# A change to a kernel

A Trainium2 kernel in raw Bass. Each change is traced through the code before it is run; then its result is given, and at the end why.

## The inputs

From the reference program:

~~~python
D_MODEL = 1024
BATCH = 1
SEQ = 512
DEPTH = 1
N_META = 16
FOURIER_GROUPS = 4
FOURIER_GROUP_DIM = 128
FOURIER_WIDTH = FOURIER_GROUPS * FOURIER_GROUP_DIM
CONV_HEADS = 8
CONV_HEAD_DIM = 64
CONV_WIDTH = CONV_HEADS * CONV_HEAD_DIM
CONV_TAPS = 3
N_BRANCHES = 2
D_FF = 2816
RMS_EPS = 1e-6
IN_COLS = FOURIER_WIDTH + 3 * CONV_WIDTH + N_BRANCHES * D_MODEL
DILATED_PATTERNS = ((128, 1), (512, 4), (2048, 16))
N_GROUPS = len(DILATED_PATTERNS)
HEADS_PER_GROUP = 4
N_HEADS_A = N_GROUPS * HEADS_PER_GROUP
HEAD_DIM = 128
QKV_WIDTH = N_HEADS_A * HEAD_DIM
ATTN_OUT = HEADS_PER_GROUP * HEAD_DIM
CONV_DIM = D_MODEL
CONV_WIDTH_2 = 31
FFN_CONV_WIDTH = 3
N_BUCKETS = 32
MAX_DISTANCE = 2048
IN_WIDTH = 3 * QKV_WIDTH + 2 * CONV_DIM + 2 * D_MODEL
LN_EPS = 1e-5
NEG_INF = -1e30
_drawn_inputs = setup_inputs
def setup_inputs(seed=0):
    out = dict(first_inputs(seed))
    for name, value in second_inputs(seed + 1).items():
        if name != "x":
            out[name + "_2"] = value
    return out
def setup_inputs(seed=0):
    import zlib
    import numpy as np
    out = dict(_drawn_inputs(seed))
    spreads = {}
    factors = {'b_gates': 8.0,
     'conv_b_mix': 7.19,
     'g_mix_post': 3.018,
     'g_ffn_pre': 2.872,
     'conv_b_ffn': 5.981,
     'g_ffn_post': 14.79,
     'b_gate_2': 38.48,
     'conv_ln_b_2': 55.926,
     'ffn_conv_b_2': 23.197,
     'rel_bias_2': 3.258,
     'conv_dw_b_2': 31.187,
     'conv_ln_g_2': 23.206,
     'norm_mix_pre_2': 4.672,
     'norm_mix_post_2': 17.342,
     'norm_ffn_pre_2': 4.257,
     'norm_ffn_post_2': 19.8}
    for name, (base, spread) in spreads.items():
        noise = np.random.default_rng([zlib.crc32(name.encode()), seed]).standard_normal(out[name].shape)
        drawn = base * np.exp(spread * noise) if base else spread * noise
        out[name] = __import__('jax').numpy.asarray(drawn.astype(out[name].dtype))
    for name, factor in factors.items():
        out[name] = (out[name] * factor).astype(out[name].dtype)
    return out
~~~

## The kernel

This version passes the check below. Parts that the changes do not touch are left out, as marked.

~~~python
from contextlib import ExitStack
import numpy as np
import concourse.bass as bass
from concourse import mybir
P = 128
D = 1024
KD = D // P
SEQ = 512
N_META = 16
L1 = N_META + SEQ
CUT = 12
N1 = L1 - CUT
# ... lines 13 to 15 left out
D_FF = 2816
KFF = D_FF // P
HALF1 = L1 // 2
ROWS = 89
RT = 3
# ... lines 21 to 23 left out
QB = SEQ // P
TAPS = 31
# ... lines 26 to 30 left out
SCALE = float(P) ** -0.5
PIECE = KD * P
PHASES = (
# ... lines 34 to 40 stand in the diff
for _name, _dc, _dt, _dg in PHASES:
    C0[_name], T0[_name], G0[_name] = _c, _t, _g
    _c, _t, _g = _c + _dc, _t + _dt, _g + _dg
CHUNKS = _c
# ... lines 45 to 51 left out
for _name, _w in VECS:
# ... lines 53 to 55 left out
READY = {}
_n = 0
for _name, _w in (("h1", 8), ("yb", 4), ("yf", 4), ("merged", 8), ("h1f", 16), ("f1", KFF), ("x2", 16), ("h2", 8),
                  ("attn", HEADS), ("silu", 8), ("mixed", 8), ("h2f", 16), ("f2", KFF)):
    _n += _w
# ... lines 61 to 78 stand in the diff
        NTH[_name, _h] = len(NTH) + 1
SPREAD = {}
for _name, _h in NTH:
    if _h != 0:
        SPREAD[_name, _h] = len(SPREAD) + 1
# ... lines 84 to 88 left out
R = 4
# ... lines 90 to 99 left out
    for kind, starts, count in (("v", V_FROM, QB), ("qk", QK_FROM, 2 * NG)):
        for i, first in enumerate(starts):
# ... lines 102 to 109 left out
        5 if head_at(_s, 2) is not None or head_at(_s, 4) is not None or head_at(_s, 5) is not None or _s in (19, 29) else \
# ... lines 111 to 113 left out
assert list(CONV_AT.values()) == list(range(KD))
MEAN_AT = 43
CENTRED_AT = {MEAN_AT - 1: (0, 1), MEAN_AT: (2, 3, 4), MEAN_AT + 1: (5, 6, 7)}
# ... lines 117 to 123 stand in the diff
SLOTS_W = 4
PAIRS_OF = {"u": (0, 3, 1, 0), "up1": (0, 3, 1, 0, 3, 1, 2, 0, 3, 1, 2, 3),
            "glu": (0, 1, 2, 3, 5, 6, 7, 4), "up2": (0, 1, 2, 3, 5, 6, 7, 4, 0, 1, 2, 3)}
# ... lines 127 to 137 left out
def bucket_runs(g):
# ... lines 139 to 141 left out
    for y in range(BIAS_W):
# ... lines 143 to 145 left out
        b = bucket_of(d)
        if runs and runs[-1][0] == b:
            runs[-1][2] = y + 1
# ... lines 149 to 155 stand in the diff
    AX = mybir.AxisListType
    ds = bass.ds
    with ExitStack() as ctx:
        def sem(name):
            return ctx.enter_context(nc.semaphore(name))
        at = [(nc.sbuf_base + 511) // 512 * 512]
        def put(name, shape, dt=F32, offset=None):
            size = int(np.prod(shape[1:])) * 4
            if offset is None:
                offset = at[0]
                at[0] += (size + 31) // 32 * 32
            assert offset + size <= nc.sbuf_usable_end, (name, offset + size)
            return nc.alloc_sbuf_tensor_at(name, list(shape), dt, offset=offset)
        raw_at = at[0]
        raw = put("raw", [P, SLOTS_W, PIECE])
        wlo = put("wlo", [P, SLOTS_W, PIECE], F32R, offset=raw_at)
        whi = put("whi", [P, SLOTS_W, PIECE], F32R)
        x_at = at[0]
        xh = put("xh", [P, KD, L1], F32R)
        xl = put("xl", [P, KD, L1], F32R)
        res = put("res", [P, KD, L1])
        vecs = put("vecs", [P, NV])
        ones = put("ones", [P, P])
        ident = put("ident", [P, P])
        sq = put("sq", [P, 2, L1])
        acc = put("acc", [P, L1])
# ... lines 182 to 186 left out
        small = put("small", [P, 16])
# ... lines 188 to 194 left out
        roots = put("roots", [P, 2, 8])
        big = (at[0] + 511) // 512 * 512
# ... lines 197 to 223 left out
        rel = put("rel", [HEADS, NG, BUCKETS], offset=big + 16 * N1 * 4 - 1024)
        fh = put("fh", [P, KFF, SEQ], F32R, offset=big)
        fl = put("fl", [P, KFF, SEQ], F32R, offset=big + KFF * SEQ * 4)
# ... lines 227 to 232 stand in the diff
        atl = put("atl", [P, HEADS, SEQ], F32R, offset=big + HEADS * SEQ * 4)
        o = big + KD * SEQ * 4
# ... lines 235 to 250 left out
        bias = put("bias", [P, 512], offset=o)
# ... lines 252 to 254 left out
        ps = ctx.enter_context(nc.psum_tensor("ps", [P, 8, 512], F32))
# ... lines 256 to 263 left out
        w_landed = [sem(f"w_landed{s}") for s in range(SLOTS_W)]
        w_hi = sem("w_hi")
        w_split = sem("w_split")
        w_used = sem("w_used")
        tile_read = sem("tile_read")
# ... lines 269 to 271 left out
        operand_ready = sem("operand_ready")
        sq_ready = sem("sq_ready")
        sqp_ready = sem("sqp_ready")
        sqp_used = sem("sqp_used")
        sq_used = sem("sq_used")
        sums_ready = sem("sums_ready")
        root_ready = sem("root_ready")
        inv_ready = sem("inv_ready")
        spread_ready = sem("spread_ready")
# ... lines 281 to 287 stand in the diff
        a_ready = sem("a_ready")
        set_up = sem("set_up")
        vstep = sem("vstep")
# ... lines 291 to 317 left out
        mean_ready = sem("mean_ready")
        centred = sem("centred")
# ... lines 320 to 326 stand in the diff
            return t.rearrange("p (h n) -> p h n", h=2)
        def tile_psum(pair, two):
            return ps[:, 2 * pair:2 * pair + 2, 0:H1] if two else ps[:, pair, :]
        def stat(name, h=None):
            w, blocks = NORMS[name]
            if h is not None:
                return ps[:, STAT + h, 0:w * blocks]
# ... lines 334 to 339 stand in the diff
            return max(i - 1, 0) * P, (i + 1) * P
        def turn_blocks(t):
# ... lines 342 to 358 left out
        def _(sp):
            sp.dma_start(vecs[:, 0:KD], vec_in[:, 0:KD]).then_inc(gain_landed, 16)
            for k in range(KD):
                sp.dma_start(res[:, k, :], x_in[:, k, :]).then_inc(x_landed[k], 16)
                if k % 2 == 0:
                    sp.dma_start(raw[:, k // 2, :], w_in[k // 2]).then_inc(w_landed[k // 2], 16)
            sp.dma_start(vecs[:, KD:], vec_in[:, KD:]).then_inc(vec_landed, 16)
            with sp.Fori(1, CHUNKS // SLOTS_W) as it:
                for s in range(SLOTS_W):
# ... lines 368 to 383 stand in the diff
            pool.memset(ident[:, :], 0.0).then_inc(set_up, 1)
            pool.memset(folded[:, :, :, :], 0.0).then_inc(set_up, 1)
# ... lines 386 to 388 left out
            pool.memset(small[:, 2:3], RMS_EPS).then_inc(set_up, 1)
            pool.memset(small[:, 3:4], LN_EPS).then_inc(set_up, 1)
# ... lines 391 to 394 left out
            pool.dma_start(rel[:, :, :], rel_in).then_inc(rel_landed, 16)
# ... lines 396 to 415 left out
            def load_bias(j):
                for g in range(NG):
                    c0, c1 = ((0, 256), (256, 384), (384, 512))[g]
                    pool.dma_start(
                        bias[:, c0:c1],
                        bass.AP(bias_copies.tensor, (g * HEADS + j) * P * BIAS_W + P - 1,
                                [[BIAS_W - 1, P], [1, c1 - c0]])).then_inc(bias_landed, 16)
            for j in range(HEADS):
                if j:
                    pool.wait_ge(max_ready, 2 * j)
                else:
                    pool.wait_ge(operand_ready, READY["x2"])
                load_bias(j)
                pool.wait_ge(exp_ready, 8 * (j + 1))
                for kind in range(2):
                    pool.dma_start(stats_rows(kind == 0, 2 * SEQ * kind), head_stats[:, 0, 4 * kind:4 * kind + 4, :]) \
                        .then_inc(stats_stored, 16)
                pool.wait_ge(stats_stored, 32 * (j + 1))
# ... lines 434 to 444 stand in the diff
                hi_part, lo_part = operand
                cols = slice(w_at * P, (w_at + 1) * P)
                for n, (w, xx) in enumerate(((whi, hi_part), (whi, lo_part), (wlo, hi_part))):
# ... lines 448 to 452 left out
            def half_passes(bank, at_, slot, w_at, k, operand, span, start, stop):
                hi_part, lo_part = operand
                a, b = span
                cols = slice(w_at * P, (w_at + 1) * P)
# ... lines 457 to 467 left out
            def one_piece_tile(phase, n, s, pair, read, operand, spans, middle=None):
                pe.wait_ge(w_split, n + (C0[phase] + 1))
                pe.wait_ge(tile_read, read + T0[phase])
                product(pair, s, 0, KD, 0, operand, spans, True, True, middle).then_inc(w_used, 1)
# ... lines 472 to 492 left out
            def halved_tiles(phase, norm, steps, operand, spans, banks, free):
                for h in range(2):
                    at = 0
                    for n, kts, k0, t, first, final in steps:
                        if h == 0:
                            pe.wait_ge(w_split, C0[phase] + n + 1)
                        if (h, t) in free:
                            pe.wait_ge(*free[h, t])
# ... lines 501 to 508 stand in the diff
                        if h == 1:
                            last.then_inc(w_used, 1)
                        elif final:
                            last.then_inc(half_done, 1)
            def norm_tiles_by_halves(phase, operand, spans, ready, post, pre, row):
# ... lines 514 to 517 left out
                pe.wait_ge(w_split, C0[phase] + 1)
                pe.wait_ge(half_read, HALF_AT[post] + len(HALF_TILES[post]))
# ... lines 520 to 573 left out
            def out_tiles(phase, post, operand, row, spans, ready):
                rotate = 2 if phase == "out1" else 4
# ... lines 576 to 582 left out
            def down_tiles(dn, post, f_name):
                half2 = [(0, SEQ // 2), (SEQ // 2, SEQ)]
                banks = ((2, 6), (3, 7))
                for m in range(6):
                    for c in range(3):
                        n = 3 * m + c
                        pe.wait_ge(w_split, C0[dn] + n + 1)
                        if c == 0:
                            pe.wait_ge(tile_read, T0[dn] + m - 3)
                        if m == 0:
                            pe.wait_ge(operand_ready, READY[f_name] - KFF + min(KD * (c + 1), KFF))
                        product(m % 4, n % 4, 0, min(KD, KFF - KD * c), KD * c, (fh, fl), [(0, SEQ)],
                                c == 0, c == 2).then_inc(w_used, 1)
                pe.wait_ge(tile_read, T0[dn] + 4)
                for c in range(2):
                    pe.wait_ge(w_split, C0[dn] + 18 + c + 1)
                    for k in range(KD):
                        for h in range(2):
                            last = half_passes(banks[h][0], 0, (18 + c) % 4, k, KD * c + k, (fh, fl), half2[h],
                                               c == 0 and k == 0, False)
                    last.then_inc(w_used, 1)
# ... lines 604 to 614 stand in the diff
                if name in SQP:
                    pe.wait_ge(sqp_used, SQP[name] + KD)
                elif h is None:
                    pe.wait_ge(sq_used, 2 + SQ[name] + KD)
                else:
                    pe.wait_ge(sq_used, 2 + SQ[name] + KD + len(HALF_TILES[name]) * h)
                if h == 0:
                    last = pe.matmul(ps[:, STAT, 0:w * blocks], ones[:, :], acc[:, 0:w * blocks], start=True, stop=True)
                else:
                    for b in range(blocks):
# ... lines 625 to 644 stand in the diff
                pe.wait_ge(inv_ready, SPREAD[name, h])
                for b in range(blocks):
                    bank, at_ = (STAT + h, b * w) if h is not None else \
                        (stat_bank(name), b * w) if blocks == QB else (STAT + b // 3, b % 3 * w)
                    last = pe.matmul(ps[:, bank, at_:at_ + w], roots[0:w, 1, b:b + 1].broadcast_to([w, P]),
                                     ident[0:w, 0:w], start=True, stop=True)
                last.then_inc(spread_ready, 1)
            def half_piece_tiles(phase, piece, slot, tile, pair, operand, spans):
                pe.wait_ge(w_split, piece + (C0[phase] + 1))
                for a in range(2):
                    pe.wait_ge(tile_read, tile + (T0[phase] + a - 3))
                    last = product(pair + a, slot, 4 * a, 4, 0, operand, spans, True, True)
# ... lines 657 to 664 stand in the diff
            row2 = [(0, SEQ)]
            half2 = [(0, SEQ // 2), (SEQ // 2, SEQ)]
            pe.wait_ge(set_up, 9)
            norm_tiles("u", (xh, xl), all1, 0, "pre1", (0, 2, 4))
            def channel_dft(p):
# ... lines 670 to 672 left out
                for r in range(RT):
                    for h in range(2):
# ... lines 675 to 677 left out
                        c0 = 2 * P + half * h
# ... lines 679 to 786 left out
            for n in range(SLOTS):
# ... lines 788 to 799 left out
                kind, i, at = in_slot(n)
# ... lines 801 to 805 left out
            pe.wait_ge(tile_read, T0["attnout"] - 1)
            pe.wait_ge(operand_ready, READY["attn"])
            pe.wait_ge(rstd_ready, 4)
            for n in range(4):
                if n:
                    pe.wait_ge(tile_read, T0["attnout"])
# ... lines 812 to 820 stand in the diff
                slot = n % SLOTS_W
                act.wait_ge(w_landed[slot], turn * 16 + 16 * (C0[phase] // SLOTS_W + n // SLOTS_W + 1))
                act.activation(whi[:, slot, :], raw[:, slot, :], ACT.Copy).then_inc(w_hi, 1)
            def piece_used(phase, n):
                act.wait_ge(w_used, n + (C0[phase] + 1))
            def square(n, src, dst):
                act.wait_ge(sq_used, n + 1)
                act.activation(dst, src, ACT.Square).then_inc(sq_ready, 1)
            def root(name, h=None, eps=2):
                w, blocks = NORMS[name]
                act.wait_ge(sums_ready, NTH[name, h])
                if h == 0:
                    act.activation(first_rstd(name), ps[:, STAT, 0:w * blocks], ACT.Sqrt, bias=small[:, eps:eps + 1],
                                   scale=1.0 / D).then_inc(root_ready, 1)
                    return
                act.activation(roots[0:w, 0, 0:blocks], ps[0:w, stat_bank(name) + (h or 0), SUMS_AT:SUMS_AT + blocks], ACT.Sqrt,
                               bias=small[0:w, eps:eps + 1], scale=1.0 / D).then_inc(root_ready, 1)
            def keep_rstd(name):
                w, blocks = NORMS[name]
# ... lines 840 to 878 left out
            def half_tile(post, t, h, bank, dst, gain):
                tiles = HALF_TILES[post]
                i = tiles.index(t)
                n = SQ[post] + tiles[0] + len(tiles) * h + i
                w, blocks = NORMS[post]
                if h == 0:
                    act.wait_ge(half_done, HALF_AT[post] + i + 1)
                square(n, ps[:, bank, 0:w * blocks], sq[:, n % 2, 0:w * blocks])
                act.activation(dst[:, t, h * w * blocks:(h + 1) * w * blocks], ps[:, bank, 0:w * blocks], ACT.Identity,
                               scale=vec(gain, t)).then_inc(tile_read if h else half_read, 1)
            def cut_by_halves(post, pre, phase, func, gain, a, second_half, dst):
                w = NORMS[post][0] * NORMS[post][1]
                after = REMOVED_AFTER[len(HALF_TILES[post])]
                root(post, 0)
                for h in range(2):
                    for k in range(-1, KD):
                        if k >= 0:
# ... lines 896 to 898 left out
                            act.activation(dst(k)[:, h * w:(h + 1) * w], res[:, k, a + h * w:a + (h + 1) * w],
                                           ACT.Identity, scale=vec(gain, k)).then_inc(x_hi, 1)
# ... lines 901 to 904 left out
                    if h == 0:
                        root(post, 1)
                        w_to_hi(phase, 0, 3)
                squares_of_res(pre, phase, a, a + 2 * w)
                after_squares(pre, phase, func)
# ... lines 910 to 915 stand in the diff
                    for s in range(4):
                        if not isinstance(it, int):
                            w_to_hi(up, it, s + 3)
                        elif s % 2:
                            for n in HI_AHEAD.get(it * 2 + s // 2, ()):
                                w_to_hi(up, 0, n)
                        if s % 2:
                            act.wait_ge(a_ready, it * 2 + (s // 2 + 1 + KFF * (up == "up2")))
                            act.activation(work[:, 1, 0:SEQ], work[:, 0, 0:SEQ], ACT.Gelu_apprx_tanh) \
# ... lines 925 to 936 stand in the diff
                        if c == 2:
                            piece_used(dn, n)
                            square(SQ[post] + m, tile_psum(m % 4, False), sq[:, m % 2, 0:SEQ])
                            act.activation(down[:, m, :], tile_psum(m % 4, False), ACT.Identity, scale=vec(gain, m)) \
                               .then_inc(tile_read, 1)
                        w_to_hi(dn, 0, n + 3)
                w_to_hi(dn, 0, 21)
                w_to_hi(dn, 0, 22)
                half_tile(post, 6, 0, 2, down, gain)
                w_to_hi(dn, 0, 23)
# ... lines 947 to 954 stand in the diff
                    square(SQ[post] + n, tile_psum(n % 2, True), halves(sq[:, n % 2, 0:N1]))
                    act.activation(halves(mix[:, n, :]), tile_psum(n % 2, True), ACT.Identity, scale=vec(gain, n)) \
                       .then_inc(tile_read, 1)
                else:
                    square(SQ[post] + n, tile_psum(n % 4, False), sq[:, n % 2, 0:SEQ])
                    act.activation(mix[:, n, :], tile_psum(n % 4, False), ACT.Identity, scale=vec(gain, n)) \
                       .then_inc(tile_read, 1)
# ... lines 962 to 1117 left out
                    staged("attnout", 2 * n + a, a, tile_psum(2 * (n % 2) + a, False), stage[:, a, 2:2 + SEQ])
# ... lines 1119 to 1121 left out
                staged("pw", n, n % 2, tile_psum(n % 4, False), stage[:, n % 2, 2:2 + SEQ])
                w_to_hi("pw", 0, n + 3)
            act.preload_act_table(ACT.Sqrt)
            out_halves("out2", "post2", mix2, "norm_mix_post_2")
            cut_by_halves("post2", "pre2f", "up2", ACT.Gelu_apprx_tanh, "norm_ffn_pre_2", N_META,
# ... lines 1127 to 1138 stand in the diff
            def step(instruction):
                instruction.then_inc(vstep, 1)
                steps[1] += 1
            def after_step():
                dve.wait_ge(vstep, steps[0] + steps[1])
# ... lines 1144 to 1150 left out
            def w_to_lo(phase, turn, n):
                slot = n % SLOTS_W
                dve.wait_ge(w_hi, turn * SLOTS_W + (C0[phase] + n + 1))
                dve.tensor_tensor(wlo[:, slot, :], raw[:, slot, :], whi[:, slot, :].bitcast(F32),
                                  ALU.subtract).then_inc(w_split, 1)
# ... lines 1156 to 1163 left out
            def add_half(post, i, h):
                tiles = HALF_TILES[post]
                n = SQ[post] + tiles[0] + len(tiles) * h + i
                w = NORMS[post][0] * NORMS[post][1]
                dve.wait_ge(sq_ready, n + 1)
                dve.wait_ge(sq_used, n + 2)
                dve.tensor_tensor(acc[:, h * w:(h + 1) * w], acc[:, h * w:(h + 1) * w], sq[:, n % 2, 0:w], ALU.add) \
                   .then_inc(sq_used, 1)
            def inverse(name, h=None):
                w, blocks = NORMS[name]
                dve.wait_ge(root_ready, NTH[name, h])
                if h == 0:
                    step(dve.reciprocal(first_rstd(name), first_rstd(name)))
                else:
                    dve.reciprocal(roots[0:w, 1, 0:blocks], roots[0:w, 0, 0:blocks]).then_inc(inv_ready, 1)
# ... lines 1179 to 1207 left out
            def updated(post, k, h, src, a):
                w = NORMS[post][0] * NORMS[post][1]
                if k == 0:
                    scaled_half(post, 0, h, src)
                if k + 1 < KD:
                    scaled_half(post, k + 1, h, src)
                dve.wait_ge(vstep, product_at[k])
                cols = res[:, k, a + h * w:a + (h + 1) * w]
                dve.tensor_tensor(cols, cols, tmp[:, k % 2, 0:w], ALU.add).then_inc(res_ready, 1)
# ... lines 1217 to 1245 left out
            def scaled(phase, n, slot, dst):
                dve.wait_ge(w_used, n + (C0[phase] + 1))
                dve.tensor_tensor(dst, tile_psum(slot, False), rstd[:, 0:SEQ], ALU.mult).then_inc(tile_read, 1)
            def scaled1(phase, n, slot, dst, by):
                dve.wait_ge(w_used, n + (C0[phase] + 1))
                dve.tensor_tensor(halves(dst), tile_psum(slot, True), halves(by), ALU.mult).then_inc(tile_read, 1)
            def two_taps_more(dst, src, at_, width, w, tile, tiles, last):
                step(dve.scalar_tensor_tensor(out=dst, in0=src(at_, width), scalar=vec(w, tile), in1=dst,
                                              op0=ALU.mult, op1=ALU.add))
# ... lines 1255 to 1260 stand in the diff
                def two_pairs(it):
                    it_n = 4 * it if isinstance(it, int) else len(PAIRS_OF[up])
                    for h in range(2):
                        dve.wait_ge(operand_ready, it * 2 + (READY[f_name] - KFF + h))
                        for s in range(2):
                            n = 2 * h + s
                            if up == "up1" and it_n + n < BY_ACT[up]:
                                dve.wait_ge(tile_read, T0[up] + n + 1)
# ... lines 1269 to 1282 left out
                            row = work[:, 2 * s, 0:SEQ]
# ... lines 1284 to 1298 left out
                        dve.tensor_tensor(f_lo, work[:, 3, 0:SEQ], f_hi.bitcast(F32), ALU.subtract) \
                           .then_inc(operand_ready, 1)
                dve.wait_ge(rstd_ready, 2 if up == "up1" else 5)
                first = len(PAIRS_OF[up]) // 4
# ... lines 1303 to 1308 stand in the diff
                        if c == 2:
                            add_squares(SQ[name] + m, SEQ, m % 2)
# ... lines 1311 to 1316 left out
            for n, free in enumerate((stage_free, stage_free, sq_used, sq_used, gate_used, gate_used)):
                dve.memset(small[:, 6 + n:7 + n], 0.0).then_inc(free, 1)
# ... lines 1319 to 1626 left out
                w_to_lo("pw", 0, n + 3)
            step(dve.memset(stage[:, :, 0:2], 0.0))
            squares_of_out("out2", "post2", SEQ)
# ... lines 1630 to 1652 stand in the diff
    return t[first:first + (count or m // P)]
def _whole(w, first=0, count=None):
# ... lines 1655 to 1658 left out
def _long(w):
    t = _weight_tiles(w).reshape(KD, P, KFF * P)
    t = np.concatenate([t, np.zeros((KD, P, 3 * PIECE - KFF * P), t.dtype)], axis=2)
    return t.reshape(KD, P, 3, PIECE).transpose(0, 2, 1, 3).reshape(-1, P, PIECE)
# ... lines 1663 to 1667 left out
def _ffn_up(w):
    t = _whole(w).reshape(2, KFF, P, PIECE)
    return t.transpose(1, 0, 2, 3).reshape(-1, P, PIECE)
def _heads(w):
    t = _whole(w, 0, 2 * NG * HEADS).reshape(2 * NG, HEADS, P, PIECE)
    def values(tiles):
        cols = np.concatenate([w[:, n * P:(n + 1) * P] for n in tiles], axis=1)
# ... lines 1675 to 1682 left out
def _dft():
# ... lines 1684 to 1686 left out
    turned = np.r_[half, 1:half]
# ... lines 1688 to 1691 left out
    rows = np.stack([np.cos(angle), -np.sin(angle)]) / np.sqrt(float(L1 * P))
    rows[:, HALF1 + 1:] = 0.0
    rows = rows.reshape(2, RT, ROWS, HALF1).transpose(2, 1, 0, 3)
    return chans, np.ascontiguousarray(rows).astype(np.float32)
def kernel(**inputs):
# ... lines 1697 to 1700 left out
    stream = np.concatenate([
        _whole(w1, 0, 4), _whole(w1, 4, 4), _whole(w1, 12, 4), _whole(w1, 8, 4), _whole(w1, 16, 16),
        np.stack([_paired(a["w_conv_out"][0]), _paired(a["w_fourier"][0][_channel_order()])], axis=1).reshape(-1, P, PIECE),
        _whole(a["w_out"][0]),
# ... lines 1705 to 1711 stand in the diff
        "x_dram": np.ascontiguousarray(rows.reshape(L1, KD, P).transpose(2, 1, 0)),
        "w_dram": stream,
        "vec_dram": np.ascontiguousarray(
            np.concatenate([a[name].reshape(-1, P) for name, _ in VECS], axis=0).T),
        "dftc_dram": chans,
# ... lines 1717 to 1727 stand in the diff
~~~

## The check

Each version is built for the chip and then run in the instruction-level simulator with its race detector on. The run must end, and the outputs must be finite and agree with the reference within bounds. A version can fail by a data race, a semaphore race, a deadlock, NaN or inf, wrong values, a read of memory that it has not written, or a refusal by the build. The simulator fills memory that was never written with NaN and refuses most reads of bytes that still belong to an earlier tile.

## Change 1, to the kernel above

~~~diff
--- before.py
+++ after.py
@@ -34,7 +34,7 @@
     ("u", 4, 4, 0), ("c", 4, 4, 0), ("v", 4, 4, 0), ("b", 4, 4, 0), ("gates1", 16, 16, 0),
     ("branches1", 8, 16, 16), ("out1", 8, 8, 0), ("up1", 44, 44, 0), ("down1", 24, 8, 0),
     ("glu", 16, 16, 0), ("heads", 52, 52, 0),
-    ("attnout", 4, 8, 8), ("pw", 8, 8, 8), ("out2", 8, 8, 0), ("up2", 44, 44, 0), ("down2", 24, 8, 0),
+    ("attnout", 4, 8, 8), ("pw", 8, 8, 8), ("out2", 8, 8, 0), ("up2", 44, 44, 0), ("down2", KFF, 0, 0),
 )
 C0, T0, G0 = {}, {}, {}
 _c = _t = _g = 0
@@ -61,18 +61,18 @@
     READY[_name] = _n
 SQ = {}
 _n = 0
-for _name, _w in (("post1", 12), ("post1f", 10), ("ln", 8), ("post2", 12), ("post2f", 10)):
+for _name, _w in (("post1", 12), ("post1f", 10), ("ln", 8), ("post2", 12)):
     SQ[_name] = _n
     _n += _w
 SQP = {name: KD * n for n, name in enumerate(("pre1", "pre1f", "pre2", "pre2f"))}
 CUT_AT = {"pre1": 0, "pre1f": 8, "pre2": 24, "pre2f": 40}
-UPDATE_AT = {"post1": 0, "post1f": 16, "post2": 32, "post2f": 48}
-HALF_TILES = {"post1": (4, 5, 6, 7), "post1f": (6, 7), "post2": (4, 5, 6, 7), "post2f": (6, 7)}
-HALF_AT = {"post1": 0, "post1f": 4, "post2": 6, "post2f": 10}
+UPDATE_AT = {"post1": 0, "post1f": 16, "post2": 32}
+HALF_TILES = {"post1": (4, 5, 6, 7), "post1f": (6, 7), "post2": (4, 5, 6, 7)}
+HALF_AT = {"post1": 0, "post1f": 4, "post2": 6}
 REMOVED_AFTER = {4: {-1: 0, 1: 1, 3: 2, 5: 3}, 2: {-1: 0, 5: 1}}
 ADDED_AFTER = {4: {-1: 0, 2: 1, 3: 2, 5: 3}, 2: {-1: 0, 5: 1}}
 NORMS = {"pre1": (L1 // 6, 6), "post1": (N1 // 6, 3), "pre1f": (N1 // 6, 6), "post1f": (P, 2), "pre2": (P, QB),
-         "ln": (P, QB), "post2": (P, 2), "pre2f": (P, QB), "post2f": (P, 2)}
+         "ln": (P, QB), "post2": (P, 2), "pre2f": (P, QB)}
 NTH = {}
 for _name in NORMS:
     for _h in (0, 1) if _name.startswith("post") else (None,):
@@ -117,7 +117,8 @@
 LN_AT = MEAN_AT + 5
 assert LN_AT + 4 <= SLOTS
 MEAN_BANK = 1
-TAIL_POOL = 3
+TURNED_AT = (5, 8)
+TOGETHER = KFF - 4
 BIAS_W = 384
 STAT = 4
 SUMS_AT = 496
@@ -149,7 +150,7 @@
         else:
             runs.append([b, y, y + 1, by])
     return runs
-def two_block_kernel(nc, x_in, w_in, vec_in, dftc_in, dftp_in, rel_in, out):
+def two_block_kernel(nc, x_in, w_in, vec_in, dftc_in, dftp_in, rel_in, gain_in, out):
     F32, F32R = mybir.dt.float32, mybir.dt.float32r
     ALU = mybir.AluOpType
     ACT = mybir.ActivationFunctionType
@@ -227,6 +228,13 @@
         down = put("down", [P, KD, SEQ], offset=x_at)
         xh2 = put("xh2", [P, KD, SEQ], F32R, offset=x_at)
         xl2 = put("xl2", [P, KD, SEQ], F32R, offset=x_at + KD * SEQ * 4)
+        gain_rows = put("gain_rows", [P, D], offset=big + 2 * KFF * SEQ * 4)
+        gained = put("gained", [P, 2, D], offset=x_at)
+        squared = put("squared", [P, SEQ], offset=x_at + 2 * D * 4)
+        token_sums = put("token_sums", [P, QB, 2], offset=x_at + 2 * D * 4 + SEQ * 4)
+        token_total = put("token_total", [P, QB], offset=x_at + 2 * D * 4 + SEQ * 4 + 32)
+        token_root = put("token_root", [P, QB], offset=x_at + 2 * D * 4 + SEQ * 4 + 64)
+        token_inv = put("token_inv", [P, QB], offset=x_at + 2 * D * 4 + SEQ * 4 + 96)
         x2h = put("x2h", [P, KD, SEQ], F32R, offset=big)
         x2l = put("x2l", [P, KD, SEQ], F32R, offset=big + KFF * SEQ * 4)
         ath = put("ath", [P, HEADS, SEQ], F32R, offset=big)
@@ -281,7 +289,14 @@
         rstd_ready = sem("rstd_ready")
         res_ready = sem("res_ready")
         x_hi = sem("x_hi")
-        update_ready = sem("update_ready")
+        rows_landed = sem("rows_landed")
+        turned = sem("turned")
+        turned_kept = sem("turned_kept")
+        block_done = sem("block_done")
+        block_summed = sem("block_summed")
+        token_total_ready = sem("token_total_ready")
+        token_root_ready = sem("token_root_ready")
+        out_ready = sem("out_ready")
         h_ready = sem("h_ready")
         h_hi = sem("h_hi")
         gate_used = sem("gate_used")
@@ -320,7 +335,6 @@
         ln_ready = sem("ln_ready")
         silu_ready = sem("silu_ready")
         stored = sem("stored")
-        tail_added = sem("tail_added")
         def vec(name, n):
             return vecs[:, VCOL[name] + n:VCOL[name] + n + 1] if isinstance(n, int) else vecs[:, ds(n + VCOL[name], 1)]
         def halves(t):
@@ -334,6 +348,8 @@
             return ps[:, stat_bank(name), :] if blocks == QB else ps[:, STAT:STAT + 2, 0:w * blocks // 2]
         def first_rstd(name):
             return rstd[:, 0:NORMS[name][0] * NORMS[name][1]]
+        def token_rows(t, h):
+            return res[:, h * KD // 2:(h + 1) * KD // 2, N_META + t * P:N_META + (t + 1) * P]
         def stat_bank(name):
             return MEAN_BANK if name == "ln" else STAT
         def nat_keys(i):
@@ -368,16 +384,15 @@
                     sp.wait_ge(w_used, it * SLOTS_W + (s - SLOTS_W + 1))
                     sp.dma_start(raw[:, s, :], w_in[ds(it * SLOTS_W + s, 1)].rearrange("a p c -> (a p) c")) \
                       .then_inc(w_landed[s], 16)
-            for h in range(2):
-                for k in range(KD):
-                    if h and k < TAIL_POOL:
-                        sp.wait_ge(tail_added, k + 1)
-                    else:
-                        sp.wait_ge(res_ready, UPDATE_AT["post2f"] + (KD - TAIL_POOL if h else 0) + k + 1)
-                    a = h * SEQ // 2
-                    sp.dma_start(out[:, k, a:a + SEQ // 2], res[:, k, N_META + a:N_META + a + SEQ // 2]) \
-                      .then_inc(stored, 16)
-            sp.wait_ge(stored, 32 * KD)
+            for n in range(CHUNKS // SLOTS_W * SLOTS_W, CHUNKS):
+                sp.wait_ge(w_used, n - SLOTS_W + 1)
+                sp.dma_start(raw[:, n % SLOTS_W, :], w_in[n]).then_inc(w_landed[n % SLOTS_W], 16)
+            for t in range(QB):
+                for h in range(2):
+                    sp.wait_ge(out_ready, 2 * t + h + 1)
+                    sp.dma_start(out[t, :, h * SEQ:(h + 1) * SEQ].rearrange("n (k c) -> n k c", k=KD // 2),
+                                 token_rows(t, h)).then_inc(stored, 16)
+            sp.wait_ge(stored, 32 * QB)
         @block.gpsimd
         def _(pool):
             pool.memset(ones[:, :], 1.0).then_inc(set_up, 1)
@@ -434,11 +449,8 @@
                 for kind in range(2):
                     pool.dma_start(head_stats[:, 1, 4 * kind:4 * kind + 4, :],
                                    stats_rows(kind == 0, 2 * SEQ * (1 - kind))).then_inc(stats_landed, 16)
-            for k in range(TAIL_POOL):
-                pool.wait_ge(update_ready, k + 1)
-                pool.tensor_tensor(res[:, k, N_META + SEQ // 2:L1], res[:, k, N_META + SEQ // 2:L1],
-                                   down[:, k, SEQ // 2:SEQ], ALU.add) \
-                    .then_inc(tail_added, 1)
+            pool.wait_ge(operand_ready, READY["attn"])
+            pool.dma_start(gain_rows[:, :], bass.AP(gain_in.tensor, 0, [[0, P], [1, D]])).then_inc(rows_landed, 16)
         @block.tensor
         def _(pe):
             def three_passes(pair, slot, w_at, k, operand, spans, start, stop):
@@ -501,8 +513,6 @@
                         for k in range(kts):
                             if h == 1 and at == 4:
                                 sum_channels(norm, 0)
-                            if norm == "post2f" and h == 1 and at == 21:
-                                first_sums(norm)
                             last = half_passes(banks[h][t], 0, n % 4, k, k0 + k, operand, spans[h],
                                                first and k == 0, final and k == kts - 1)
                             at += 1
@@ -604,11 +614,52 @@
                 steps = [(20, 6, 2 * KD, 0, False, True), (21, KD, 0, 1, True, False), (22, KD, KD, 1, False, False),
                          (23, 6, 2 * KD, 1, False, True)]
                 halved_tiles(dn, post, steps, (fh, fl), half2, banks, {})
-            def tiles_after_norm(phase, tiles, operand, spans):
+            def down_by_tokens():
+                def products(n, t, h):
+                    pe.wait_ge(w_split, C0["down2"] + n + 1)
+                    pe.wait_ge(operand_ready, READY["f2"] - KFF + n + 1)
+                    rows, cols = slice(t * P, (t + 1) * P), slice(h * SEQ, (h + 1) * SEQ)
+                    for m, (f, w) in enumerate(((fh, whi), (fl, whi), (fh, wlo))):
+                        last = pe.matmul(ps[:, 2 * t + h, :], f[:, n, rows], w[:, n % SLOTS_W, cols],
+                                         start=n == 0 and m == 0, stop=n == KFF - 1 and m == 2)
+                    return last
+                for pieces, blocks in (((0, 1), (2, 3)), ((0, 1), (0, 1))):
+                    for t in blocks:
+                        for n in pieces:
+                            for h in range(2):
+                                if t < 2 and n == 0:
+                                    pe.wait_ge(tile_read, T0["down2"] - 3 + 2 * t + h)
+                                last = products(n, t, h)
+                last.then_inc(w_used, 2)
+                for n in range(2, TOGETHER):
+                    for t in range(QB):
+                        for h in range(2):
+                            last = products(n, t, h)
+                    last.then_inc(w_used, 1)
+                for t in range(QB):
+                    for h in range(2):
+                        for n in range(TOGETHER, KFF):
+                            last = products(n, t, h)
+                        last.then_inc(block_done, 1)
+            def turn_residual(n):
+                if n:
+                    pe.wait_ge(turned_kept, 4 * n)
+                for t in range(2 * n, 2 * n + 2):
+                    for h in range(2):
+                        for c in range(KD // 2):
+                            last = pe.transpose(ps[:, 4 + 2 * (t % 2) + h, c * P:(c + 1) * P],
+                                                res[:, h * KD // 2 + c, N_META + t * P:N_META + (t + 1) * P],
+                                                ident[:, :])
+                        last.then_inc(turned, 1)
+            def tiles_after_norm(phase, tiles, operand, spans, points=()):
                 rotate = 4
-                with pe.Fori(len(PAIRS_OF[phase]) // 4, tiles // 4) as it:
-                    for s in range(4):
-                        one_piece_tile(phase, it * 4 + s, s, s % rotate, it * 4 + (s - rotate + 1), operand, spans)
+                ends = (len(PAIRS_OF[phase]) // 4,) + points + (tiles // 4,)
+                for n, (first, end) in enumerate(zip(ends, ends[1:])):
+                    if n:
+                        turn_residual(n - 1)
+                    with pe.Fori(first, end) as it:
+                        for s in range(4):
+                            one_piece_tile(phase, it * 4 + s, s, s % rotate, it * 4 + (s - rotate + 1), operand, spans)
             def sum_channels(name, h=None):
                 w, blocks = NORMS[name]
                 bank, first = (stat_bank(name), 0) if h is None else (STAT + h, h * blocks)
@@ -625,20 +676,6 @@
                         at_ = SUMS_AT + b
                         last = pe.matmul(ps[0:w, bank, at_:at_ + 1], acc[:, (first + b) * w:(first + b + 1) * w],
                                          ones[:, 0:1], start=True, stop=True)
-                last.then_inc(sums_ready, 1)
-            def first_sums(name):
-                w, blocks = NORMS[name]
-                pe.wait_ge(sq_used, 2 + SQ[name] + KD + 1)
-                for b in range(blocks):
-                    pe.matmul(ps[0:w, b, SUMS_AT:SUMS_AT + 1], acc[:, (blocks + b) * w:(blocks + b + 1) * w],
-                              ones[:, 0:1], start=True, stop=False)
-            def last_sums(name):
-                w, blocks = NORMS[name]
-                n = SQ[name] + KD + 1
-                pe.wait_ge(sq_ready, n + 1)
-                for b in range(blocks):
-                    last = pe.matmul(ps[0:w, b, SUMS_AT:SUMS_AT + 1], sq[:, n % 2, b * w:(b + 1) * w],
-                                     ones[:, 0:1], start=False, stop=True)
                 last.then_inc(sums_ready, 1)
             def spread_inverse(name, h=None):
                 w, blocks = NORMS[name]
@@ -657,8 +694,11 @@
                 last.then_inc(w_used, 1)
             def ffn(up, dn, operand, row, halves_, h_name, f_name, before, norm, after):
                 norm_tiles_by_halves(up, operand, halves_, READY[h_name] - 2 * KD, before, norm, row)
-                tiles_after_norm(up, 2 * KFF, operand, row)
-                down_tiles(dn, after, f_name)
+                tiles_after_norm(up, 2 * KFF, operand, row, TURNED_AT if up == "up2" else ())
+                if dn == "down1":
+                    down_tiles(dn, after, f_name)
+                else:
+                    down_by_tokens()
             all1 = [(0, L1 // 2), (L1 // 2, L1)]
             cut1 = [(CUT, CUT + H1), (CUT + H1, L1)]
             row1 = [(0, H1), (H1, N1)]
@@ -812,9 +852,7 @@
                 half_piece_tiles("attnout", n, n, 2 * n, 2 * (n % 2), (ath, atl), row2)
             one_piece_tiles("pw", KD, (sh, sl), row2, READY["silu"] - KD)
             out_tiles("out2", "post2", (xh2, xl2), row2, half2, READY["mixed"] - KD)
-            ffn("up2", "down2", (xh2, xl2), row2, half2, "h2f", "f2", "post2", "pre2f", "post2f")
-            last_sums("post2f")
-            spread_inverse("post2f", 1)
+            ffn("up2", "down2", (xh2, xl2), row2, half2, "h2f", "f2", "post2", "pre2f", None)
         @block.scalar
         def _(act):
             def w_to_hi(phase, turn, n):
@@ -910,6 +948,23 @@
             def staged(phase, n, slot, src, dst, func=ACT.Identity):
                 act.wait_ge(stage_free, n + (G0[phase] + 1))
                 act.activation(dst, src, func).then_inc(tile_read, 1)
+            def keep_turned(n):
+                for t in range(2 * n, 2 * n + 2):
+                    for h in range(2):
+                        act.wait_ge(turned, 2 * t + h + 1)
+                        act.activation(token_rows(t, h), ps[:, 4 + 2 * (t % 2) + h, :].rearrange("p (k c) -> p k c", c=P),
+                                       ACT.Copy).then_inc(turned_kept, 1)
+            def down_by_tokens():
+                for n in range(3, KFF):
+                    w_to_hi("down2", 0, n)
+                for t in range(QB):
+                    for h in range(2):
+                        act.wait_ge(block_done, 2 * t + h + 1)
+                        act.activation(squared[:, :], ps[:, 2 * t + h, :], ACT.Square,
+                                       accum_out=token_sums[:, t, h:h + 1]).then_inc(block_summed, 1)
+                    act.wait_ge(token_total_ready, t + 1)
+                    act.activation(token_root[:, t:t + 1], token_total[:, t:t + 1], ACT.Sqrt, bias=small[:, 2:3],
+                                   scale=1.0 / D).then_inc(token_root_ready, 1)
             def ffn(up, dn):
                 unrolled = len(PAIRS_OF[up]) // 4
                 def up_body(it):
@@ -925,12 +980,19 @@
                                .then_inc(gelu_ready, 1)
                 for it in range(unrolled):
                     up_body(it)
-                with act.Fori(unrolled, KFF // 2) as it:
-                    up_body(it)
+                ends = (unrolled,) + (TURNED_AT if up == "up2" else ()) + (KFF // 2,)
+                for n, (first, end) in enumerate(zip(ends, ends[1:])):
+                    if n:
+                        keep_turned(n - 1)
+                    with act.Fori(first, end) as it:
+                        up_body(it)
                 act.preload_act_table(ACT.Sqrt)
+                if dn == "down2":
+                    down_by_tokens()
+                    return
                 act.wait_ge(tile_read, T0[dn])
-                post = "post1f" if dn == "down1" else "post2f"
-                gain = "g_ffn_post" if dn == "down1" else "norm_ffn_post_2"
+                post = "post1f"
+                gain = "g_ffn_post"
                 for m in range(6):
                     for c in range(3):
                         n = 3 * m + c
@@ -947,8 +1009,7 @@
                 half_tile(post, 7, 0, 6, down, gain)
             def second_down_half(dn, i):
                 piece_used(dn, (20, 23)[i])
-                half_tile("post1f" if dn == "down1" else "post2f", 6 + i, 1, (3, 7)[i], down,
-                          "g_ffn_post" if dn == "down1" else "norm_ffn_post_2")
+                half_tile("post1f", 6 + i, 1, (3, 7)[i], down, "g_ffn_post")
             def out_tile(phase, post, n, mix, gain):
                 piece_used(phase, n)
                 if phase == "out1":
@@ -1127,12 +1188,6 @@
                           lambda i: second_out_half("out2", "post2", mix2, "norm_mix_post_2", i),
                           lambda k: xh2[:, k, :])
             ffn("up2", "down2")
-            root("post2f", 0)
-            second_down_half("down2", 0)
-            second_down_half("down2", 1)
-            act.wait_ge(sums_ready, NTH["post2f", 1])
-            act.activation(roots[:, 0, 0:2], ps[:, 0:2, SUMS_AT], ACT.Sqrt, bias=small[:, 2:3], scale=1.0 / D) \
-               .then_inc(root_ready, 1)
         @block.vector
         def _(dve):
             steps = [0, 0]
@@ -1255,6 +1310,26 @@
                 after_step()
                 last(dve.scalar_tensor_tensor(out=dst, in0=src(at_ + 2, width), scalar=vec(w, tile + 2 * tiles),
                                               in1=dst, op0=ALU.mult, op1=ALU.add))
+            def down_by_tokens():
+                for n in range(3, KFF):
+                    w_to_lo("down2", 0, n)
+                dve.wait_ge(rows_landed, 16)
+                for t in range(QB):
+                    for h in range(2):
+                        dve.wait_ge(block_done, 2 * t + h + 1)
+                        step(dve.tensor_tensor(gained[:, t % 2, h * SEQ:(h + 1) * SEQ], ps[:, 2 * t + h, :],
+                                               gain_rows[:, h * SEQ:(h + 1) * SEQ], ALU.mult))
+                    dve.wait_ge(block_summed, 2 * t + 2)
+                    dve.tensor_tensor(token_total[:, t:t + 1], token_sums[:, t, 0:1], token_sums[:, t, 1:2], ALU.add) \
+                       .then_inc(token_total_ready, 1)
+                    dve.wait_ge(token_root_ready, t + 1)
+                    step(dve.reciprocal(token_inv[:, t:t + 1], token_root[:, t:t + 1]))
+                    after_step()
+                    for h in range(2):
+                        rows = token_rows(t, h)
+                        dve.scalar_tensor_tensor(
+                            out=rows, in0=gained[:, t % 2, h * SEQ:(h + 1) * SEQ].rearrange("p (k c) -> p k c", c=P),
+                            scalar=token_inv[:, t:t + 1], in1=rows, op0=ALU.mult, op1=ALU.add).then_inc(out_ready, 1)
             def ffn(up, dn, off, w, b, name, f_name):
                 def for_gelu(instruction):
                     instruction.then_inc(a_ready, 1)
@@ -1303,6 +1378,9 @@
                 for it in range(first):
                     two_pairs(it)
                 loop(KFF // 2, 14, two_pairs, first)
+                if dn == "down2":
+                    down_by_tokens()
+                    return
                 start_sum(SEQ)
                 for m in range(6):
                     for c in range(3):
@@ -1630,23 +1708,7 @@
             update_by_halves("post2", "pre2f", "up2", mix2, N_META, "norm_ffn_pre_2", lambda k: xh2[:, k, :],
                              lambda k: xl2[:, k, :])
             inverse_of_res("up2", "pre2f", SEQ)
-            ffn("up2", "down2", 0, "ffn_conv_w_2", "ffn_conv_b_2", "post2f", "f2")
-            inverse("post2f", 0)
-            add_half("post2f", 0, 1)
-            after_step()
-            for k in range(KD):
-                updated("post2f", k, 0, down, N_META)
-            inverse("post2f", 1)
-            dve.wait_ge(spread_ready, SPREAD["post2f", 1])
-            c0 = SEQ // 2
-            for k in range(0, KD, 2):
-                dve.tensor_tensor(down[:, k:k + 2, c0:SEQ], down[:, k:k + 2, c0:SEQ],
-                                  stat("post2f", 1).rearrange("p (o n) -> p o n", o=1).broadcast_to([P, 2, SEQ // 2]),
-                                  ALU.mult).then_inc(update_ready, 2)
-            for k in range(TAIL_POOL, KD):
-                dve.wait_ge(update_ready, k + 1)
-                cols = res[:, k, N_META + c0:L1]
-                dve.tensor_tensor(cols, cols, down[:, k, c0:SEQ], ALU.add).then_inc(res_ready, 1)
+            ffn("up2", "down2", 0, "ffn_conv_w_2", "ffn_conv_b_2", None, "f2")
 def _weight_tiles(w, first=0, count=None):
     k, m = w.shape
     t = w.reshape(k // P, P, m // P, P).transpose(2, 1, 0, 3)
@@ -1705,7 +1767,7 @@
         _ffn_up(a["w_up"][0]), _long(a["w_down"][0]),
         _glu(w2), _heads(w2), _whole(w2, 52, 16),
         _paired(a["w_attn_out_2"][0]), _whole(a["conv_pw_w_2"][0]), _whole(a["w_out_2"][0]),
-        _ffn_up(a["w_up_2"][0]), _long(a["w_down_2"][0])])
+        _ffn_up(a["w_up_2"][0]), a["w_down_2"][0].reshape(KFF, P, D)])
     rows = np.concatenate([a["meta_tokens"], a["x"][0]], axis=0)
     chans, positions = _dft()
     arrays = {
@@ -1717,11 +1779,11 @@
         "dftp_dram": positions,
         "rel_dram": np.ascontiguousarray(a["rel_bias_2"].T.reshape(NG, HEADS, BUCKETS).transpose(1, 0, 2)),
     }
+    arrays["gain_dram"] = np.ascontiguousarray(a["norm_ffn_post_2"].reshape(1, D))
     nc = _bacc.Bacc("TRN2", target_bir_lowering=False, num_devices=1)
     args = [nc.dram_tensor(name, v.shape, mybir.dt.from_np(v.dtype), kind="ExternalInput").ap()
             for name, v in arrays.items()]
-    out = nc.dram_tensor("out_dram", (P, KD, SEQ), mybir.dt.float32, kind="ExternalOutput").ap()
+    out = nc.dram_tensor("out_dram", (QB, P, D), mybir.dt.float32, kind="ExternalOutput").ap()
     two_block_kernel(nc, *args, out)
     r = _run(nc, [arrays], core_ids=[0])
-    got = r.results[0]["out_dram"]
-    return np.ascontiguousarray(got.transpose(2, 1, 0)).reshape(1, SEQ, D)
+    return np.ascontiguousarray(r.results[0]["out_dram"]).reshape(1, SEQ, D)
~~~

### Trace

1. The hunks in order:
- PHASES: `down2` becomes KFF=22 pieces with 0 tiles.
- SQ, UPDATE_AT, HALF_TILES, HALF_AT and NORMS lose `post2f`.
- TURNED_AT=(5,8) and TOGETHER=18 replace TAIL_POOL.
- Signature: `gain_in` is added.
- SBUF: `gain_rows` at big+2·KFF·SEQ·4; `gained`, `squared` and the token columns at `x_at`.
- Semaphores: eight added; `update_ready` and `tail_added` removed.
- SP: a tail weight loop and new stores.
- Pool: the tail add is replaced by the gain DMA.
- PE: `down_by_tokens`, `turn_residual`, split up2 loops; `first_sums` and `last_sums` removed.
- ACT: `keep_turned`, `down_by_tokens`.
- DVE: `down_by_tokens`; the old tail removed.
- Host: `w_down_2` reshaped, output (QB,P,D).

2. Piece counts. Before down2: 16+16+8+8+44+24+16+52+4+8+8+44 = 248, so C0["down2"]=248 and CHUNKS=270. The SP Fori runs to 67 and covers chunks up to 267. The tail handles 268 and 269 in slots 0 and 1, waiting `w_used` 265 and 266. ACT's wait for n=20 is 16·(62+5+1)=16·68, and slot 0 lands chunks 0,4,…,268, which is 68 landings. It agrees.

3. Does `w_used` reach 266? Pieces 0 and 1 give `then_inc(w_used, 2)`, making 250. Pieces 2 to 17 give one each, making 266. Pieces 18 to 21 sit in slots 2,3,0,1 and need no reuse. Chunk 252 waits 249 and gets 250 once both pieces 0 and 1 are finished in all blocks. Chunk 269 replaces piece 17 at 266. Nothing is overwritten early.

4. Deadlock at the start of down2? PE needs pieces 0 and 1. ACT's last up iteration, it=10, converts n=it·4+s+3 up to 46, which is down2 piece 2. `down_by_tokens` starts at 3 on both ACT and DVE. Piece 3 is chunk 251 and needs `w_used` 248, reached at the end of up2. Piece 4 needs 250, which needs `tile_read` T0 from up2's last read and the first f2 operands. DVE makes those before its piece loop. The DVE lines that convert pieces 0 to 2 are left out, but the up2 loop around them is unchanged.

5. Operand rows. `a["w_down_2"][0].reshape(KFF, P, D)` gives piece n partition p = row 128n+p, 1024 columns = PIECE. PE takes `f[:, n, rows]` as [128 ff,128 tokens] stationary and `w[..., cols]` as [128,512] moving. The result is tokens × 512 channels, one full fp32 bank. `start` is set once per bank and eight banks hold eight groups, so no group clears another's written bits.

6. Banks 0–3 at the switch. Up2 tiles 40–43 sit there. For t=0,h=0 the wait is T0−3, tile 40 read; for t=1,h=1 it is T0, tile 43 read. Blocks 2 and 3 take banks 4–7 first, without such a wait. Who last read them? `keep_turned(1)` on ACT. PE's `w_split` 249 follows `w_hi` 249, issued by ACT at it=10, after `keep_turned(1)`. The Trainium skill's TensorE page makes ScalarE strict FIFO, so the later conversion's completion closes this.

7. Banks 4–7 at the first turn. Up2 tiles 4–7 used banks 5,6,7,4. The PE loop Fori(3,5) ends with tile 19 waiting `tile_read` T0+16, so tiles 4–7 are read and the norm statistics consumed. Turn 1 waits `turned_kept` 4. Later up2 tiles use banks 0–3 only.

8. Turning in place. Four transposes take `res[:, 4h+c, block t]` into columns c·128 of bank 4+2(t%2)+h. ACT waits `turned` 2t+h+1 and writes `token_rows(t, h)`, the same four blocks. `h * KD // 2` is 0 then 4. No block is overwritten before its own transpose. Are other `res` readers finished? The pre2f squares and cuts precede the rstd that the read up2 tiles needed. PE iterations (3,5),(5,8),(8,11) match ACT's, so neither side waits across a point the other has not reached.

9. Old sites. `gained` at x_at covers 8192 bytes, `squared` 2048, and the columns start at 10240; all lie within xh2's 16384. PE reads xh2 only in up2. DVE and ACT write there after `block_done`, which follows on PE, whose matmuls complete in order. `gained[:, t%2]` is reused by DVE itself after reading.

10. `gain_rows` spans big+90112 to big+94208, right behind fl. The Pool DMA waits READY["attn"], and DVE waits `rows_landed` 16 before reading. Who else holds those bytes between attention and down2 is in left-out lines, as is the total space; `put` asserts the latter. The source pattern [[0,P],[1,D]] only repeats a source, which is legal.

11. Data chain at the end. ACT writes token_sums[t,h]; DVE waits `block_summed` 2t+2, adds and signals `token_total_ready` t+1. ACT takes the root and signals t+1; DVE inverts through `step` and `after_step`. The latter also covers both `gained` writes. Every read has its signal. For t=3 the counts are 8, 4 and 4. The arithmetic is y·gain/rms(y)+residual, with eps from small[:,2]=RMS_EPS. Is the turned residual visible to DVE? `token_root_ready` comes from ACT after all `keep_turned` writes.

12. Can ACT and DVE meet in a bank? Both wait only `block_done` 2t+h+1 and read `ps[:, 2 * t + h, :]`, one for Square, one for the product. The Trainium skill's PSUM page says colliding reads by two engines in one bank and quadrant raise an error on silicon. Neither wait separates them. The bytes are only read, so no value can be changed by order; whether the simulator's detector reports two reads is not shown. This stays the main open risk.

13. Removed parts. The `tail_added`, `update_ready` and `post2f` users in SP, Pool, ACT, PE and DVE all go together. NTH and SPREAD lose only trailing entries. `ffn` with name None uses SQ[name] only past DVE's early return. HALF_AT[None] is not reached.

14. Output. SP waits `out_ready` 2t+h+1, eight stores, final 16·8=128=32·QB. DRAM row t·128+n, channels h·512+(k,c), matches `token_rows`. The reshape to (1,SEQ,D) is direct.

15. Weighing: counts, slots, banks and layouts close. The riskiest new write is PE's into banks 4–7, closed by `w_split` 249 behind `keep_turned(1)`. The shared ACT/DVE read of one bank, then the unseen neighbours of `gain_rows`, remain as doubts. A pass is forecast, with a bank conflict as the likeliest alternative.

Verdict before the run: it passes the check (chance of passing: 66 in 100).

### Result

The version failed with a data race.

~~~text
PsumBankConflict: PSUM bank conflict (core 0): Activation READ(ps) and the earlier DVE READ(ps) both use PSUM bank 0, partitions 0-31, and nothing orders them: the earlier instruction is DVE instruction #1555 and engine Activation is only synchronized with DVE instructions through #1554.
Prior Instruction I-12573 : DVE TensorTensor wait:S[block_done]>=1 out=[dt.float32@gained_95_set:[[2048, 128], [1, 512]]] in=[dt.float32@ps_set:[[4096, 128], [1, 512]], dt.float32@gain_rows_94_set:[[1024, 128], [1, 512]]] op=AluOpType.mult  update:S[vstep]++1
Current Instruction I-9537 : ACT Activation wait:S[block_done]>=1 out=[dt.float32@squared_96_set:[[512, 128], [1, 512]], dt.float32@token_sums_97_set:[[8, 128], [1, 1]]] in=[dt.float32@ps_set:[[4096, 128], [1, 512]], 0, 1, 0] func=ActivationFunctionType.Square  update:S[block_summed]++1
~~~

## Trying a fix

Step 12 found it: `block_done` 1 releases ACT's Square (I-9537) and DVE's product (I-12573) on bank 0, unordered past DVE #1554. The repair must order all eight pairs; DVE waiting `block_summed` 2t+h+1 does so and still implies PE's `block_done`.

~~~diff
--- before.py
+++ after.py
@@ -1317,5 +1317,5 @@
                 for t in range(QB):
                     for h in range(2):
-                        dve.wait_ge(block_done, 2 * t + h + 1)
+                        dve.wait_ge(block_summed, 2 * t + h + 1)
                         step(dve.tensor_tensor(gained[:, t % 2, h * SEQ:(h + 1) * SEQ], ps[:, 2 * t + h, :],
                                                gain_rows[:, h * SEQ:(h + 1) * SEQ], ALU.mult))
~~~

ACT increments `block_summed` once per Square, so each DVE product follows the Square of its own bank, while later Squares use other banks. No cycle arises: both Squares of block t precede ACT's wait for `token_total_ready` t+1. The later wait for 2t+2 stays valid. Remaining risks are ACT's repeated writes of `squared` without a wait and the end of the kernel, which the stopped run had not reached. A pass is more likely than not. Chance of passing: 84 in 100.

The patched version failed with a data race.

~~~text
RaceCondition: Single-core race (core 0)
WRITE(squared_96) without proper synchronization with prior op WRITE(squared_96) which is Activation instruction #735, but this WRITE is only synchronized with Activation instructions through #734.
Prior Instruction I-9537 : ACT Activation wait:S[block_done]>=1 out=[dt.float32@squared_96_set:[[512, 128], [1, 512]], dt.float32@token_sums_97_set:[[8, 128], [1, 1]]] in=[dt.float32@ps_set:[[4096, 128], [1, 512]], 0, 1, 0] func=ActivationFunctionType.Square  update:S[block_summed]++1
Current Instruction I-9539 : ACT Activation wait:S[block_done]>=2 out=[dt.float32@squared_96_set:[[512, 128], [1, 512]], dt.float32@token_sums_97_set+1:[[8, 128], [1, 1]]] in=[dt.float32@ps_set+512:[[4096, 128], [1, 512]], 0, 1, 0] func=ActivationFunctionType.Square  update:S[block_summed]++1
~~~

### A second try, on top of the first

The first fault is gone; one that it hid now shows. I-9537 is the Square for t=0, h=0 (`block_done` 1) and I-9539 the one for h=1 (`block_done` 2). Both write all 512 columns of `squared`. ACT is instruction #735's own engine, yet is synchronized only through #734, because PE's `block_done` says nothing of ACT's previous Square. The added `squared[:, :]` line set it off. Between blocks `token_total_ready` closes the same gap, since DVE sends it after `block_summed` 2t+2; only h=1 lacks an order, in all four blocks. ACT waiting for its own `block_summed` 2t+h+1 after each Square supplies it and needs no second buffer. `gained` needs nothing: DVE's wait for `block_summed` 5 follows ACT's wait for `token_total_ready` 2, which DVE issued after block 0's last reads.

~~~diff
--- before.py
+++ after.py
@@ -963,4 +963,5 @@
                         act.activation(squared[:, :], ps[:, 2 * t + h, :], ACT.Square,
                                        accum_out=token_sums[:, t, h:h + 1]).then_inc(block_summed, 1)
+                        act.wait_ge(block_summed, 2 * t + h + 1)
                     act.wait_ge(token_total_ready, t + 1)
                     act.activation(token_root[:, t:t + 1], token_total[:, t:t + 1], ACT.Sqrt, bias=small[:, 2:3],
~~~

The increment that ACT awaits belongs to the Square just issued, so its count is 2t+h+1 and it always arrives; no cycle is added, and the next write of `squared` comes after the previous one. DVE's waits on the same semaphore keep their counts. The token columns are distinct for every t and h. What remains is the rest of the tail, stores and final values, none of it reached so far, which keeps some doubt. Chance of passing: 85 in 100.

The patched version passed the check.

The runs confirm both causes: the bank conflict left with the first patch, the second passed, though not run on a chip. Both faults are cured with real waits. Given up is the overlap of ACT's Square and DVE's product on one bank. The new wait after h=1 repeats what `act.wait_ge(token_total_ready, t + 1)` already implies. DVE's wait for `block_summed` 2t+2 before the sum now repeats the product's.

## Why change 1 failed

The Trainium skill's page on PSUM bars two engines from one bank and quadrant at once, reads included. Before the change ACT alone read the down tiles' PSUM, and DVE took their SBUF copies in `sq` and `down`. A chip would be exposed too: the page measured such reads raising the error and mostly returning wrong data.

The second rule is the check's: a write by ScalarE over its own earlier write needs a wait or an explicit drain that shows that the earlier one has completed. The old `square` had it, through `act.wait_ge(sq_used, n + 1)` and the two slots of `sq`. Nothing printed reads `squared`, so the order of its writes alone changes no output value. The second patch therefore answers the check's report; as far as the printed code shows, the outputs did not depend on it.

The trace in hindsight. Step 12 found the first fault and kept it as "the main open risk", but discounted it. It saw that "Neither wait separates them" and weakened that with "The bytes are only read, so no value can be changed by order". That was assumed: the rule it had just cited covers reads against reads. Step 15 then ranked a pair with no order at all below a pass.

Step 9 closed `squared` by its size and by PE's reads of the old bytes, and did not ask what orders its eight writes among themselves. Its "PE reads xh2 only in up2" is also false, since `out_tiles("out2", "post2", (xh2, xl2), row2, half2, READY["mixed"] - KD)` reads it too; that call comes earlier on PE, so nothing turns on it here. Step 11's "Every read has its signal" covers reads, not these writes. The second run objected to them, and the patched version waits for `block_summed` between them.

Step 4 holds: `w_used` 250 follows the products of pieces 0 and 1, and `tile_read` is awaited up to T0. Step 2's piece counts hold on recounting: 248 before down2 and 270 in all.

To carry over. When a change gives the same quadrant of one PSUM bank two readers on different engines, look for semaphore waits, direct or through a third engine, that put one after the other; a shared wait on the producer orders neither against the other, and both being reads does not excuse it. For a scratch tile written repeatedly, look also for a wait that covers the previous write, even on the same engine.
